# A change to a kernel

A Trainium2 kernel in Tile. Each change is traced through the code before it is run; then its result is given, and at the end why.

## The inputs

From the reference program:

~~~python
D_MODEL = 1024
BATCH = 1
SEQ = 256
DEPTH = 2
D_MIX = D_MODEL
HEAD_DIM = 64
A_HEADS = 4
A_WIDTH = A_HEADS * HEAD_DIM
A_CHUNK = 128
B_HEADS = 8
B_DK = 64
B_DV = 64
B_WIDTH = B_HEADS * B_DV
B_CONV = 4
B_CHUNK = 64
C_HEADS = 4
C_DK = 32
C_DV = 64
C_KEY = C_HEADS * C_DK
C_WIDTH = C_HEADS * C_DV
C_RANK = 16
C_TAU = 16.0
C_CHUNK = 64
D_FF = 2816
ALPHA = (2.0 * DEPTH) ** 0.25
BETA_INIT = (8.0 * DEPTH) ** -0.25
EPS = 1e-5
SPLITS = (A_WIDTH, A_WIDTH,
          3 * B_WIDTH, B_WIDTH, B_HEADS, B_HEADS,
          C_KEY, C_KEY, C_WIDTH, C_WIDTH, C_RANK)
D_IN = sum(SPLITS)
DEPTH_2 = 1
MIX_WIDTH = D_MODEL
A_WIDTH_2 = MIX_WIDTH // 2
B_WIDTH_2 = MIX_WIDTH - A_WIDTH_2
A_HEADS_2 = A_WIDTH_2 // HEAD_DIM
B_HEADS_2 = B_WIDTH_2 // (2 * HEAD_DIM)
DIL_PATTERNS = ((128, 1), (512, 4), (2048, 16))
BAND_BLOCK = 128
Q_BLOCK = 128
N_EXPERTS = 32
TOP_K = 4
D_FF_2 = D_MODEL
SWIGLU_LIMIT = 7.0
SWIGLU_ALPHA = 1.702
MOE_BLOCK = 128
RMS_EPS = 1e-6
def setup_inputs(seed=0):
    out = dict(first_inputs(seed))
    for name, value in second_inputs(seed + 1).items():
        if name != "x":
            out[name + "_2"] = value
    return out
def setup_inputs(seed=0):
    import zlib
    import numpy as np
    out = dict(_drawn_inputs(seed))
    spreads = {}
    factors = {'sgu_ln_g': 5.6,
     'sgu_ln_b': 8.0,
     'gla_gate_up': 2.705,
     'gla_gate_b': 5.015,
     'gla_norm_g': 2.787,
     'norm1_g_2': 3.433,
     'a_q_norm_g_2': 8.0,
     'a_k_norm_g_2': 8.0,
     'b_q_norm_g_2': 6.852,
     'b_k_norm_g_2': 6.672,
     'lambda_q1_2': 62.232,
     'lambda_k1_2': 200.0,
     'lambda_q2_2': 3.185,
     'diff_norm_g_2': 4.298,
     'b_router_2': 17.279,
     'b_gate_up_2': 38.856,
     'b_down_2': 48.944,
     'norm2_g_2': 2.814}
    for name, (base, spread) in spreads.items():
        noise = np.random.default_rng([zlib.crc32(name.encode()), seed]).standard_normal(out[name].shape)
        drawn = base * np.exp(spread * noise) if base else spread * noise
        out[name] = jnp.asarray(drawn.astype(out[name].dtype))
    for name, factor in factors.items():
        out[name] = (out[name] * factor).astype(out[name].dtype)
    return out
~~~

## The kernel

This version passes the check below. Parts that the changes do not touch are left out, as marked.

~~~python
import itertools
import math
from contextlib import ExitStack
import concourse.bass as bass
import concourse.tile as tile
from concourse import mybir
from concourse._compat import with_exitstack
F32 = mybir.dt.float32
F32R = mybir.dt.float32r
AF = mybir.ActivationFunctionType
OP = mybir.AluOpType
AX = mybir.AxisListType
PSUM = bass.MemoryType.PSUM
P = 128
D = 1024
KD = D // P
T = 256
# ... lines 18 to 22 left out
    for _ in steps:
# ... lines 24 to 26 left out
class Kernel:
# ... lines 28 to 32 left out
        self.raw = pool("raw", 4)
# ... lines 34 to 44 left out
    def n(self, s):
        self.uid += 1
        return f"{s}_{self.uid}"
    def bank(self, tag="m"):
        return self.ps.tile([P, 512], F32, tag="m", name=self.n("m"), bufs=4)
    def wide(self):
        return self.ps.tile([P, 2, 512], F32, tag="w", name=self.n("w"), bufs=2)
    def consts(self):
        nc, c = self.nc, self.const
        with self.tc.tile_pool(name="cscratch", bufs=1) as tmp:
            self.make_consts(tmp)
        self.xn = [self.keep.tile([P, D], F32, name=f"xn{t}") for t in range(2)]
        self.xT = self.xp.tile([P, KD, 2 * T], F32R, tag="xT", name="xT")
    def make_consts(self, tmp):
# ... lines 59 to 61 left out
        self.ident = c.tile([P, P], F32, name="ident")
        nc.vector.tensor_scalar(self.ident, io, 0.0, None, op0=OP.is_equal)
# ... lines 64 to 66 left out
    def mix_consts(self, tmp, io):
        nc, c = self.nc, self.modp
        def iota(shape, pattern, base=0, mult=0, name=None):
# ... lines 70 to 76 left out
        self.same = c.tile([P, P], F32, name="same")
        nc.vector.tensor_scalar(self.same, f64, p64, None, op0=OP.is_equal)
        self.incl = c.tile([P, P], F32, name="incl")
        nc.vector.scalar_tensor_tensor(self.incl, io, 0.0, self.same, op0=OP.is_ge, op1=OP.mult)
        self.after = c.tile([P, P], F32, name="after")
        nc.vector.scalar_tensor_tensor(self.after, io, 0.0, self.same, op0=OP.is_lt, op1=OP.mult)
# ... lines 83 to 96 left out
        self.ms = c.tile([P, 64], F32, name="ms")
        nc.vector.tensor_scalar(self.ms, fi, pm, None, op0=OP.is_gt)
# ... lines 99 to 120 left out
        r = self.raw.tile([P, 2048], F32, tag="raw", name=self.n("raw"))
# ... lines 122 to 149 left out
    def row_into(self, r, src, queue=None):
        (queue or self.nc.gpsimd).dma_start(r, bass.AP(tensor=src.tensor, offset=src.offset, ap=[[0, P], [1, src.shape[-1]]]))
    def rows(self, pool, src, width, name, queue=None):
# ... lines 153 to 174 left out
    def to_T(self, src, t, ks=range(KD), psum=None, halves=None):
        nc = self.nc
        ks = list(ks)
        for at in range(0, len(ks), 4):
# ... lines 179 to 189 left out
    def residual(self, acc, t, scale):
        for q in range(2):
            x = self.xn[t][:, q * 512 : (q + 1) * 512]
            self.nc.vector.scalar_tensor_tensor(acc[q], x, scale, acc[q], op0=OP.mult, op1=OP.add)
    def add_norm(self, pool, t, acc, eps, g, b, y):
        nc = self.nc
        st = pool.tile([P, 2, 6], F32, tag="ln_s", name=self.n("st"), bufs=2)
        for h in range(2):
            nc.vector.bn_stats(st[:, h], acc[h])
# ... lines 199 to 201 left out
        hs = [slice(h * 512, (h + 1) * 512) for h in range(2)]
        for h, s in enumerate(hs):
            nc.vector.scalar_tensor_tensor(y[:, s], acc[h], mv[:, 0:1], g[:, s], op0=OP.subtract, op1=OP.mult)
        for s in hs:
            nc.vector.scalar_tensor_tensor(self.xn[t][:, s], y[:, s], r, b[:, s], op0=OP.mult, op1=OP.add)
    def up_pieces(self, w1, w3, c, small=False):
        src = [w[:, c * 256 : (c + 1) * 256].rearrange("(k p) f -> p k f", p=P) for w in (w1, w3)]
        if small:
            return [[self.piece(s[:, :, j * P : (j + 1) * P]) for s in src] for j in range(2)]
        raw = [self.piece(s) for s in src]
        return [[r[:, :, j * P : (j + 1) * P] for r in raw] for j in range(2)]
# ... lines 213 to 215 left out
    def ffn(self, w1, w3, w2, ln_g, ln_b, defer=2, extra=2, ahead=None, then=None, hook={}, after=None):
        nc = self.nc
        NCH = D_FF // 256
        then = then or (lambda t: self.to_T(self.xn[t], t))
        ahead = ahead or self.up_ahead(w1, w3, True)
        with self.tc.tile_pool(name=self.n("ffn"), bufs=2, reuse_waits="tile") as pool:
            acc = [[self.bank() for _ in range(2)] for _ in range(2)]
            def up(c):
                halves, hl = ahead if c == 0 else (self.up_pieces(w1, w3, c), None)
                gT = pool.tile([P, 2, 2 * T], F32R, tag="gT", name=self.n("gT"), bufs=3)
                for j in range(2):
                    w = self.wide()
# ... lines 228 to 236 left out
                    nc.scalar.activation(tmp, w[:, :, T:], AF.Copy)
# ... lines 238 to 243 left out
                    nc.scalar.activation(gT[:, j, :T], gf, AF.Copy)
                    nc.vector.tensor_tensor(gT[:, j, T:], gf, gT[:, j, :T].bitcast(F32), op=OP.subtract)
                return gT
            def products(gT, j, t, q, h, l, first, stop):
                gh = gT[:, j, t * P : (t + 1) * P]
                gl = gT[:, j, T + t * P : T + (t + 1) * P]
                mm = lambda g, w, start, stop: nc.tensor.matmul(acc[t][q], g, w[:, 0, q * 512 : (q + 1) * 512], start=start, stop=stop, skip_group_check=True)
                mm(gh, h, first, False)
                mm(gh, l, False, False)
                mm(gl, h, False, stop)
            def down(c, gT):
                r = self.piece(w2[c * 256 : (c + 1) * 256, :].rearrange("(k p) f -> p k f", p=P))
                late = c >= NCH - defer
                pools = (pool, "dh", 2 * extra), (pool, "dl", 2 * extra)
                for j in range(2):
                    h, l = self.split(r[:, j : j + 1], pools=pools if c >= NCH - extra else None)
                    if late:
                        kept.append((gT, j, h, l))
                    for t in range(1 if late else 2):
                        for q in range(2):
                            products(gT, j, t, q, h, l, c == 0 and j == 0, (c in (0, NCH - 1)) and j == 1)
                        if c == 0 and j == 1:
                            self.residual(acc[t], t, 2.0 * ALPHA)
            def norm(t):
                self.add_norm(pool, t, acc[t], 4e-5, g_row, b_row, pool.tile([P, D], F32, tag="ln_y", name=self.n("y"), bufs=1))
            kept, prev = [], None
            for c in range(NCH):
                gT = up(c)
                if c == 2:
                    g_row = self.rows(pool, ln_g, D, "ln_g", nc.sync)
                    b_row = self.rows(pool, ln_b, D, "ln_b", nc.sync)
                hook.get(c, lambda: None)()
                if prev is not None:
                    down(c - 1, prev)
                prev = gT
            down(NCH - 1, prev)
# ... lines 280 to 293 left out
    def load_x(self):
        for t in range(2):
            self.nc.sync.dma_start(self.xn[t], self.a["x"][0, t * P : (t + 1) * P, :])
            self.to_T(self.xn[t], t)
    def natural_parts(self, srcs, n, q, low=None):
        r = self.raw.tile([P, 2048], F32, tag="raw", name=self.n("raw"))
        v = r[:, : 4 * n].rearrange("p (k f) -> p k f", k=4)
        at = 0
        for s in srcs:
            s = s[q * 512 : (q + 1) * 512, :].rearrange("(k p) f -> p k f", p=P)
            self.nc.sync.dma_start(v[:, :, at : at + s.shape[2]], s)
            at += s.shape[2]
        for kk in (0, 2):
            yield self.split(v[:, kk : kk + 2], low)
    def natural(self, srcs, n, parts=None):
        w, hl = self.wide(), list(parts[1]) if parts else []
        def products(ks, t):
            for k in ks:
# ... lines 312 to 316 left out
                self.nc.tensor.matmul(w[:, t, :n], xl, h, start=False, stop=(k == KD - 1))
        if parts:
            for t in range(2):
                products(range(KD), t)
# ... lines 321 to 328 left out
    def mixing_loads(self, l, pool):
# ... lines 330 to 340 left out
        for name, w in (("gdn_a_log", 8), ("gdn_dt_bias", 8), ("gla_gate_b", 128), ("gla_norm_g", 64), ("gdn_norm_g", 64),
                        ("sgu_ln_g", 256), ("sgu_ln_b", 256)):
            self.par[name] = self.rows(pool, a[name][l], w, name)
    def mixing_params(self):
        nc, par = self.nc, self.par
        b = self.bank()
        nc.tensor.transpose(b[:, :P], par["pt"], self.ident)
# ... lines 348 to 351 left out
        for h in range(4):
            nc.tensor.transpose(b[:, h * P : (h + 1) * P], ws[:, h * P : (h + 1) * P], self.ident)
        nc.vector.tensor_tensor(ws.rearrange("p (h i) -> p h i", h=4), b.rearrange("p (h i) -> p h i", h=4),
                                self.causal[:, None, :].to_broadcast([P, 4, P]), op=OP.mult)
    def mixing(self, l, ahead, after):
        nc, a, tc = self.nc, self.a, self.tc
        cols = lambda c0, c1: a["w_in"][l][:, c0:c1]
        with tc.tile_pool(name=self.n("mix"), bufs=1, reuse_waits="tile") as mp, tc.tile_pool(name=self.n("md"), bufs=1, space=bass.MemoryType.DRAM) as dp:
# ... lines 360 to 364 left out
            nc.scalar.activation(n1, w[:, :, :288], AF.Copy)
# ... lines 366 to 384 left out
            def gates():
# ... lines 386 to 389 left out
                yield
            acc = []
            def out(ks):
                acc.extend(self.wide() for _ in range(2))
                for k0 in ks:
                    for t in range(2):
                        self.to_T(self.mix[t], t, range(k0, k0 + 2))
                    yield from self.out_gemm(acc, a["w_out"][l], lambda k: self.xT[:, k], (k0,), k0 == ks[0], False, ALPHA)
# ... lines 398 to 410 left out
            def products(ks, t, qs):
                for k in ks:
                    xh, xl = (self.xT[:, k, at + t * P : at + (t + 1) * P] for at in (0, T))
                    for q in qs:
                        h, lo = (x[:, 0, q * 512 : (q + 1) * 512] for x in hl[k - 2])
                        for x, w, stop in ((xh, h, False), (xh, lo, False), (xl, h, k == 5)):
                            nc.tensor.matmul(acc[t][:, q], x, w, start=False, stop=stop, skip_group_check=True)
            def norm(t):
                self.add_norm(mp, t, [acc[t][:, 0], acc[t][:, 1]], 1e-5, g_row, b_row, self.b4("y"))
# ... lines 420 to 427 left out
            self.to_T(self.xn[0], 0)
            self.ahead = after()
            norm(1)
            self.to_T(self.xn[1], 1)
# ... lines 432 to 441 left out
    def out_gemm(self, acc, w, xT, ks, first, last, scale=None, gain=None):
        nc = self.nc
        for k0 in ks:
# ... lines 445 to 447 left out
            for j in range(2):
                h, lo = self.split(r[:, j : j + 1])
                k = k0 + j
                start, stop = first and k == ks[0], last and k == ks[-1] + 1
                closed = start and scale is not None
                for t in range(2):
                    xh = xT(k)[:, t * P : (t + 1) * P]
                    xl = xT(k)[:, T + t * P : T + (t + 1) * P]
                    mm = lambda q, x, w, start, stop: nc.tensor.matmul(acc[t][:, q], x, w[:, 0, q * 512 : (q + 1) * 512], start=start, stop=stop, skip_group_check=True)
# ... lines 457 to 460 left out
                    if closed:
                        self.residual([acc[t][:, 0], acc[t][:, 1]], t, scale)
                self.beside()
                yield
# ... lines 465 to 477 left out
    def sgu(self, cols):
# ... lines 479 to 494 left out
        yield
        for t in range(2):
# ... lines 497 to 504 left out
            yield
    def gla_cols(self, cols):
# ... lines 507 to 511 left out
        for t in range(2):
            nc.scalar.activation(vr[t][:, :256], w[:, t, :256], AF.Copy)
        return vr
    def gla(self, n1, vr):
# ... lines 516 to 521 left out
        for t in range(2):
            b = self.bank()
            nc.tensor.transpose(b[:, 0:P], n1[:, t, 16:144], self.ident)
            nc.tensor.transpose(b[:, P : 2 * P], n1[:, t, 144:272], self.ident)
            nc.tensor.transpose(b[0:32, 2 * P : 3 * P], n1[:, t, 256:288], self.ident)
            nc.scalar.activation(qkT[:, :, t], b[:, : 2 * P].rearrange("p (a i) -> p a i", a=2), AF.Copy)
            nc.scalar.activation(cgT[:, t], b[0:32, 2 * P : 3 * P], AF.Copy)
# ... lines 529 to 554 left out
        yield
# ... lines 556 to 568 left out
        yield
        S = [None] * 4
        for n in range(3):
            t, c = n // 2, n % 2
            r = slice(c * 64, c * 64 + 64)
# ... lines 574 to 580 left out
        yield
        for t in range(2):
            b = self.bank()
            for c in range(2):
                n = 2 * t + c
                r = slice(c * 64, c * 64 + 64)
                if n:
                    nc.tensor.matmul(b[r, :256], qd[:, n * 64 : n * 64 + 64], S[n], start=True, stop=False, skip_group_check=True)
                for h in range(4):
                    nc.tensor.matmul(b[r, h * 64 : h * 64 + 64], pT[r, t * 256 + h * 64 : t * 256 + h * 64 + 64], vr[t][r, h * 64 : h * 64 + 64],
                                     start=(n == 0 and h == 0), stop=True, skip_group_check=True)
            o = self.b2("go")[:, :256]
            nc.scalar.activation(o, b[:, :256], AF.Copy)
            self.gate_out(o, vr[t][:, 256:512], 4, self.mix[t][:, 768:1024])
            yield
    def conv(self, cols, b0, eng=None):
# ... lines 597 to 600 left out
        for half in range(2):
            blk = b0 + 2 * half
            r = self.piece(cols(512 + blk * P, 512 + (blk + 2) * P).rearrange("(k p) f -> p k f", p=P))
            w = self.wide()
# ... lines 605 to 608 left out
            nc.scalar.activation(pre, w[:, 0].rearrange("p (b i) -> p b i", b=2), AF.Copy)
# ... lines 610 to 616 left out
    def unit(self, x, bias):
# ... lines 618 to 628 left out
        for t in range(2):
            out.append(self.held("KQ", "KQ", 4).rearrange("p (b i) -> p b i", b=4))
            ts = slice(t * P, (t + 1) * P)
            nc.vector.tensor_tensor(out[t], x[:, :, ts], rs[:, :, ts], op=OP.mult)
        return out
    def ada_start(self):
# ... lines 635 to 638 left out
        yield
        b = self.wide()[:, 0]
        nc.tensor.transpose(b[:, :P], ct, self.ident)
# ... lines 642 to 644 left out
    def ada(self, r, pool):
        nc, a, sp = self.nc, self.a, self.modp
        if r == 0:
            yield from self.ada_start()
        m = sp.tile([P, 512], F32, name=f"mod{r}")
        br = sp.tile([P, 512], F32, tag="modt", name=f"bada{r}")
        src = a["b_ada_2"]
        nc.gpsimd.dma_start(br, bass.AP(tensor=src.tensor, offset=src.offset + r * 2048, ap=[[512, 4], [0, 32], [1, 512]]))
        acc = pool.tile([P, 4, 512], F32, tag="ada", name=self.n("ada"))
        def load(k):
            for hf in range(2):
                v = pool.tile([P, 2, 512], F32, tag="adaw", name=self.n("adaw"), bufs=4)
                c0 = r * 2048 + hf * 1024
                nc.sync.dma_start(v, a["w_ada_2"][0][k * P : (k + 1) * P, c0 : c0 + 1024].rearrange("p (j f) -> p j f", j=2))
# ... lines 659 to 661 left out
        yield
        for k in range(KD):
            if k < KD - 1:
                load(k + 1)
            for hf in range(2):
                v, o = pieces.pop(0), acc[:, 2 * hf : 2 * hf + 2]
# ... lines 668 to 671 left out
            yield
        w = self.wide()[:, 0]
        for j in range(4):
            nc.tensor.matmul(w[32 * j : 32 * j + 32, :], self.ones[:, :32], acc[:, j], start=True, stop=True, tile_position=(0, 32 * j))
        nc.vector.tensor_tensor(m, w, br, op=OP.add)
        self.mod.append(m)
        yield
    def gain_rows(self, A, name, scratch):
        self.row_into(scratch, self.a[name], self.nc.sync)
        yield
        self.nc.vector.scalar_tensor_tensor(A, A, 1.0, scratch, op0=OP.add, op1=OP.mult)
        yield
    def mod_out(self):
        self.mods = self.ctx.enter_context(self.tc.tile_pool(name="mods", bufs=1, space=bass.MemoryType.DRAM)).tile([3, 4, 512], F32, name="mods")
# ... lines 686 to 688 left out
    def mod_row(self, r, ix):
        src = self.mods[ix // 2, 2 * (ix % 2) : 2 * (ix % 2) + 2].rearrange("a f -> (a f)")
        self.nc.gpsimd.dma_start(r, bass.AP(tensor=src.tensor, offset=src.offset, ap=[[0, P], [1, D]]))
        return r
    def second_consts(self, sp):
# ... lines 694 to 698 left out
        tmp = self.raw.tile([P, 2048], F32, tag="raw", name=self.n("raw"))
# ... lines 700 to 711 left out
        for at, val in ((2.0, math.log(2.0)), (3.0, math.log(1.5))):
# ... lines 713 to 718 left out
    def mod_norm(self, t, src, A, B, h, sq, halves=None):
        nc = self.nc
        ss = self.sp.tile([P, 1], F32, tag="mn_s", name=self.n("mn_s"), bufs=2)
        nc.scalar.activation(sq, src, AF.Square, accum_out=ss)
        r = self.rstd(self.sp, ss, 1e-6, scale=1.0 / D)
        hs = [slice(q * 512, (q + 1) * 512) for q in range(2)]
        for s in hs:
            nc.vector.tensor_tensor(h[:, s], src[:, s], A[:, s], op=OP.mult)
# ... lines 727 to 729 left out
    def attention_loads(self, ap):
# ... lines 731 to 739 left out
        dg = self.rows(ap, a["diff_norm_g_2"][0], 128, "dg", nc.sync)
        self.att_par = gt, lq, dg
    def route_loads(self, pool, scratch):
        nc, a = self.nc, self.a
        wr = scratch.tile([P, KD, 32], F32, name="wr")
        nc.gpsimd.dma_start(wr, a["w_router_2"][0].rearrange("(k p) e -> p k e", p=P))
        br = self.rows(pool, a["b_router_2"][0], 32, "br")
        w = pool.tile([P, KD, 2, 32], F32R, name="wrs")
        nc.scalar.activation(w[:, :, 0], wr, AF.Copy)
        nc.vector.tensor_tensor(w[:, :, 1], wr, w[:, :, 0].bitcast(F32), op=OP.subtract)
        self.route_par = br, w.rearrange("p k s e -> p k (s e)")
    def attention(self, after_norm, scratch, ob, ahead):
        nc, a = self.nc, self.a
        with self.tc.tile_pool(name="att", bufs=1, reuse_waits="tile") as ap:
# ... lines 754 to 774 left out
            nc.tensor.transpose(b[:, :P], gt, self.ident)
# ... lines 776 to 786 left out
            def qk(i, w, col):
# ... lines 788 to 795 left out
                def turn():
                    for t in range(2):
                        b = self.bank()
                        for p in range(4):
                            nc.tensor.transpose(b[:, p * P : (p + 1) * P], sq[:, t, p * P : (p + 1) * P], self.ident)
                        nc.scalar.activation(out[:, :, t * P : (t + 1) * P], b.rearrange("p (a i) -> p a i", a=4), AF.Copy, scale=gcol[:, col : col + 1])
                return out, turn
            def values(i, v):
                w = self.natural([cols(i)], 512)
                for t in range(2):
                    nc.scalar.activation(v[t], w[:, t], AF.Copy)
                return v
            parts = ((0, slice(0, P)), (1, slice(P, 384)))
            def scores(q, k, rows, p, bias):
                b = self.bank()
                nc.tensor.matmul(b[:, 0:P], q[rows, p, 0:P], k[rows, p, 0:P], start=True, stop=True)
                nc.tensor.matmul(b[:, P:384], q[rows, p, P:T], k[rows, p, 0:T], start=True, stop=True)
# ... lines 813 to 823 left out
            def transposed(s):
                b = self.bank()
                for i in range(3):
                    nc.tensor.transpose(b[:, i * P : (i + 1) * P], s[:, i * P : (i + 1) * P], self.ident)
                eT = ap.tile([P, 384], F32, tag="eT", name=self.n("eT"), bufs=3)
                nc.scalar.activation(eT, b[:, :384], AF.Copy)
                return eT
            kept = {}
            def a_scores(p):
                for hd in (2 * p, 2 * p + 1):
                    s, den = scores(qa, ka, slice(hd % 2 * 64, hd % 2 * 64 + 64), p, self.biasA[:, hd])
                    for t, cs in parts:
                        nc.vector.tensor_scalar(s[:, cs], s[:, cs], den[:, t : t + 1], None, op0=OP.mult)
                    kept[hd] = s
            def a_values(p):
                eT = [transposed(kept[2 * p + c]) for c in range(2)]
                o = self.bank()
                for c in range(2):
                    r, hd = slice(c * 64, c * 64 + 64), 2 * p + c
# ... lines 843 to 846 left out
                nc.scalar.activation(hi, o[:, :T], AF.Copy)
                nc.vector.tensor_tensor(lo, o[:, :T], hi.bitcast(F32), op=OP.subtract)
            def b_scores(hd):
                s0, d0 = scores(qb, kb, slice(0, 64), hd, self.biasB[:, hd])
                s1, d1 = scores(qb, kb, slice(64, 128), hd, self.biasB[:, hd])
                nc.vector.tensor_scalar(d1, d1, nlam, None, op0=OP.mult)
                for t, cs in parts:
                    nc.vector.tensor_scalar(s0[:, cs], s0[:, cs], d0[:, t : t + 1], None, op0=OP.mult)
                    nc.vector.scalar_tensor_tensor(s0[:, cs], s1[:, cs], d1[:, t : t + 1], s0[:, cs], op0=OP.mult, op1=OP.add)
                kept[hd] = s0
            def b_values(hd):
# ... lines 858 to 863 left out
                oc = slice(hd * P, (hd + 1) * P)
# ... lines 865 to 870 left out
            def b_turn(t):
                b = self.bank()
                for k in range(4):
                    nc.tensor.transpose(b[:, k * P : (k + 1) * P], ob[t][:, k * P : (k + 1) * P], self.ident)
                v = b.rearrange("p (k i) -> p k i", k=4)
                hi = xT2[4][:, :, t * P : (t + 1) * P]
                nc.scalar.activation(hi, v, AF.Copy)
# ... lines 878 to 904 left out
            acc = [self.wide() for _ in range(2)]
            at((a_scores, 1)), at((a_values, 0)), at((a_scores, 2)), at((a_values, 1), (a_scores, 3))
            at((a_values, 2)), at((a_values, 3))
            drain(self.out_gemm(acc, a["w_out_2"][0], xk, (4, 6, 0), True, False, 1.0, g1))
            r = self.scaled(self.piece(a["w_out_2"][0][2 * P : 4 * P, :].rearrange("(k p) f -> p k f", p=P)), g1)
            hl = [self.split(r[:, j : j + 1]) for j in range(2)]
            for t in range(2):
                for q in range(2):
                    for k in (2, 3):
                        xh, xl = (xk(k)[:, o + t * P : o + (t + 1) * P] for o in (0, T))
                        h, lo = (x[:, 0, q * 512 : (q + 1) * 512] for x in hl[k - 2])
                        for x, w, stop in ((xh, h, False), (xh, lo, False), (xl, h, k == 3)):
                            nc.tensor.matmul(acc[t][:, q], x, w, start=False, stop=stop, skip_group_check=True)
        return acc
    def moe_consts(self):
# ... lines 920 to 922 left out
        self.before = c.tile([P, P], F32, name="before")
        nc.vector.tensor_tensor(self.before, self.causal, self.ident, op=OP.subtract)
# ... lines 925 to 927 left out
        nc.vector.tensor_reduce(self.eye32, self.ident.rearrange("p (j e) -> p e j", j=4), AX.X, OP.add)
    def route(self, mp, acc, rb):
        nc, a = self.nc, self.a
        E = 32
        br, wr = self.route_par
        halves = [self.raw2.tile([P, 4, 2 * T], F32R, tag="raw2", name=self.n("xT3")) for _ in range(2)]
# ... lines 934 to 937 left out
        for t in range(2):
            src = acc[t].rearrange("p a b -> p (a b)")
            self.mod_norm(t, src, *self.rows2, self.h2[t], rb.tile([P, D], F32, tag=f"h{t}", name=self.n("sq")), halves)
            c = self.bank()[0:64, : 2 * P]
            for k in range(KD):
                x = halves[k // 4].rearrange("p k (s t i) -> p k s t i", s=2, t=2)[:, k % 4, :, t]
                nc.tensor.matmul(c, wr[:, k], x, start=(k == 0), stop=(k == KD - 1))
            lt = mp.tile([64, 2 * P], F32, name=self.n("lT"))
            nc.scalar.activation(lt, c, AF.Copy)
            for s in range(2):
                nc.tensor.matmul(w[:, t], lt[:, s * P : (s + 1) * P], self.eye32[0:64], start=(s == 0), stop=(s == 1))
            nc.scalar.activation(self.xn[t], src, AF.Copy)
# ... lines 950 to 959 left out
        wide = lambda x: x.to_broadcast([P, 2, 4, E])
        nc.vector.tensor_tensor(one, wide(self.i64[:, None, None, :E]), wide(ixf[:, :, 0:4, None]), op=OP.is_equal)
# ... lines 962 to 969 left out
    def gates(self):
# ... lines 971 to 976 left out
        nc.vector.reciprocal(den, den)
        nc.vector.tensor_tensor(ex, ex, den[:, :, None].to_broadcast([P, 2, 4]), op=OP.mult)
        nc.vector.tensor_tensor(one, one, ex[:, :, :, None].to_broadcast([P, 2, 4, E]), op=OP.mult)
        nc.vector.tensor_reduce(self.gate, one.rearrange("p t j e -> p t e j"), AX.X, OP.add)
        c = self.bank()[:, :E]
        nc.tensor.matmul(c, self.ones, mask[:, 0], start=True, stop=False)
        nc.tensor.matmul(c, self.ones, mask[:, 1], start=False, stop=True)
        cnt = mo.tile([P, E + 1], F32, name="cnt")
        nc.vector.tensor_copy(cnt[:, :E], c)
# ... lines 986 to 998 stand in the diff
        take = lambda pool, tag: pool.tile([P, 2048], F32, tag=tag, name=self.n("rawm"))
        while True:
            yield take(self.rawE, "rawE")
            yield take(self.rawE, "rawE")
            x = self.xp.tile([P, 2, 2048], F32, tag="xT", name=self.n("rawm"))
            for i in range(2):
                yield x[:, i]
            for name in ("slotp", "slotp", "raw", "raw", "slotp", "slotp", "raw", "raw", "raw2", "raw2", "slotp", "slotp", "raw3", "raw2", "raw2"):
                yield take(getattr(self, name), name.removesuffix("p"))
# ... lines 1008 to 1014 stand in the diff
        if src is not None:
            r = self.raw.tile([P, 2048], F32, tag="raw", name=self.n("rawm"))
            v = r.rearrange("p (k f) -> p k f", k=src.shape[1])
            self.nc.sync.dma_start(v, src)
            return v
        if not self.ready:
            self.prefetch(1)
        return self.ready.pop(0)
    def gather(self, place, n):
        for t in range(2):
            self.nc.vector.tensor_tensor(self.oh[:, t, :n], self.i64[:, None, :].to_broadcast([P, n, 64]), place[t][:, :, None].to_broadcast([P, n, 64]), op=OP.is_equal)
        return self.mo2.tile([P, KD, 4 * 64], F32, tag="XT", name=self.n("XT"), bufs=1), self.oh
    def tokens(self, XT, lo, hi):
        nc = self.nc
        at = self.oh.rearrange("p t e s -> p t (e s)")
        for k0 in range(0, KD, 4):
            w = self.wide()
            wv = w.rearrange("p a (b c) -> p (a b) c", b=2)[:, :, lo:hi]
            for k in range(4):
                ks = slice((k0 + k) * P, (k0 + k + 1) * P)
                for t in range(2):
                    nc.tensor.matmul(wv[:, k], self.h2[t][:, ks], at[:, t, lo:hi], start=(t == 0), stop=(t == 1))
            nc.scalar.activation(XT[:, k0 : k0 + 4, lo:hi], wv, AF.Copy)
    def gated(self, oh, gate, n):
        G = []
        for t in range(2):
            g = self.mo2.tile([P, 4, 2, 64], F32, tag=f"G{t}", name=self.n("G"), bufs=1)
            for d in range(2):
                self.nc.gpsimd.tensor_tensor(g[:, :n, d], oh[:, t, :n], gate[t][:, :, None].to_broadcast([P, n, 64]), op=OP.mult)
            G.append(g)
        return G
    def gate_up(self, src, sel, XT):
        nc = self.nc
        gu = self.wide()
        for k in range(KD):
            r = self.moe_piece(src(k))
# ... lines 1051 to 1053 left out
                    nc.tensor.matmul(gu[c * 64 : c * 64 + 64, b], XT[:, k], r[:, 0, f0 : f0 + 512], start=(k == 0), stop=False)
        for b in range(2):
            for c in range(2):
                j = slice(32 * (2 * b + c), 32 * (2 * b + c) + 32)
                nc.tensor.matmul(gu[c * 64 : c * 64 + 64, b], sel[j], self.bgu[j], start=False, stop=True)
        g, u, s = self.mg, self.mu.pop(0), self.ms
        self.mu.append(u)
        nc.vector.tensor_scalar(g, gu[:, 0], 7.0, None, op0=OP.min)
        nc.vector.tensor_scalar(u, gu[:, 1], 7.0, -7.0, op0=OP.min, op1=OP.max)
        nc.scalar.activation(s, g, AF.Sigmoid, scale=1.702)
# ... lines 1064 to 1092 stand in the diff
                nc.tensor.matmul(acc[t][c], GT[r, t * P : (t + 1) * P], y[r, :], start=first, stop=first or last, skip_group_check=True)
# ... lines 1094 to 1099 stand in the diff
        with tc.If(most > 64):
            with tc.For_i(0, 32, 1) as e:
                have = nc.values_load(self.cnt[0:1, bass.ds(e, 1)], min_val=0, max_val=T)
                def part(r):
                    sel = mo.tile([P, 64], F32, tag="osel", name=self.n("osel"))
                    nc.vector.tensor_copy(sel, self.eye32[:, bass.ds(e, 1)].to_broadcast([P, 64]))
                    pl = mo.tile([P, 2, 1], F32, tag="opl", name=self.n("opl"))
                    gt = mo.tile([P, 2, 1], F32, tag="ogt", name=self.n("ogt"))
                    for t in range(2):
                        nc.vector.tensor_scalar(pl[:, t], self.place[:, t, bass.ds(e, 1)], -64.0 * r, None, op0=OP.add)
                        nc.vector.tensor_copy(gt[:, t], self.gate[:, t, bass.ds(e, 1)])
                    XT, oh = self.gather([pl[:, t] for t in range(2)], 1)
                    self.tokens(XT, 0, 64)
                    G = self.gated(oh, [gt[:, t] for t in range(2)], 1)
                    gu = lambda k: a["w_gate_up_2"][0][bass.ds(e, 1), k * P : (k + 1) * P, :].rearrange("o p f -> p o f")
                    dn = lambda q: a["w_down_2"][0][bass.ds(e, 1), q * 256 : (q + 1) * 256, :].rearrange("o (k p) f -> p (o k) f", p=P)
                    self.down(dn, sel, self.gate_up(gu, sel, XT[:, :, :64]), [g[:, 0] for g in G], acc, False, True)
                with tc.If(have > 64):
                    part(1)
# ... lines 1119 to 1124 stand in the diff
        L = [self.wl.tile([P, 1024], F32, tag="wl", name=self.n("wl")) for _ in range(4)]
        self.h2 = H[:2]
        self.mu = [H[2][:, 0:512], H[2][:, 512:]]
        self.aT = H[3][:, 0:512].rearrange("p (s c i) -> p s c i", s=4, c=2)
        self.GT = H[3][:, 512 : 512 + T]
        self.bgu, self.g2 = L[0][:, 0:512], L[0][:, 512:]
        self.bd = L[1][0:32, :]
        self.mg, self.ms = L[2][:, 0:512], L[2][:, 512:]
        self.oh = L[3][:, 0:512].rearrange("p (t e s) -> p t e s", t=2, e=4)
        at = 512
        for name, shape in (("one", (4, E)), ("mask", (E,)), ("gate", (E,)), ("place", (E,)), ("top", (8,))):
            n = 2 * math.prod(shape)
            x = L[3][:, at : at + n]
            setattr(self, name, x.rearrange("p (t j e) -> p t j e", t=2, j=4) if len(shape) == 2 else x.rearrange("p (t e) -> p t e", t=2))
# ... lines 1139 to 1141 left out
        nc.sync.dma_start(self.bd, a["b_down_2"][0])
        for c in range(2):
            g = self.mods[2, 2 + c]
            nc.sync.dma_start(self.g2[c * 64 : c * 64 + 64], bass.AP(tensor=g.tensor, offset=g.offset, ap=[[0, 64], [1, 512]]))
    def moe(self):
        nc, a = self.nc, self.a
        prev = G = None
        listed = lambda i: None
        sel = lambda e: self.eye32[:, e : e + 1].to_broadcast([P, 64])
        of = lambda x, e: [x[:, t, e : e + 4] for t in range(2)]
        for e in range(33):
            if e < 32:
                if e % 4 == 0:
                    XT, oh = self.gather(of(self.place, e), 4)
                    self.tokens(XT, 0, 64 if e == 0 else 256)
                    if e == 0:
                        self.gates()
                act = self.gate_up(listed, sel(e), XT[:, :, (e % 4) * 64 : (e % 4) * 64 + 64])
            if e == 0:
                self.tokens(XT, 64, 256)
# ... lines 1162 to 1181 stand in the diff
        self.load_x()
        ffn = lambda l, i, ln, **k: self.ffn(a[f"ffn{i}_w1"][l], a[f"ffn{i}_w3"][l], a[f"ffn{i}_w2"][l], a[f"ln{ln}_g"][l], a[f"ln{ln}_b"][l], ahead=self.ahead, **k)
        to_ffn = lambda l, i: lambda: self.up_ahead(a[f"ffn{i}_w1"][l], a[f"ffn{i}_w3"][l], low=nc.gpsimd)
        columns = lambda srcs, n: lambda: (None, (x for q in range(2) for x in self.natural_parts(srcs, n, q, nc.gpsimd)))
        def with_ada(r, f, *x, loads=lambda: None, **k):
            with tc.tile_pool(name=self.n("ada"), bufs=1, reuse_waits="tile") as pool:
                steps = self.ada(r, pool)
                f(*x, hook={c: lambda c=c: (next(steps, None), c == 1 and loads()) for c in range(11)}, **k)
        self.ahead = None
        for l in range(2):
            with tc.tile_pool(name=self.n("par"), bufs=1) as pool:
# ... lines 1193 to 1199 left out
        self.rawE = ctx.enter_context(tc.tile_pool(name="rawE", bufs=2, side="right", reuse_waits="tile"))
        rb = self.dense.enter_context(tc.tile_pool(name="rowp", bufs=1, side="right", reuse_waits="tile"))
        rows = lambda *ixs: [self.mod_row(rb.tile([P, D], F32, tag=f"row{i}", name=f"row{ix}"), ix) for i, ix in enumerate(ixs)]
        rows1 = rows(1, 0)
        h = [rb.tile([P, D], F32, tag=f"h{t}", name=f"h{t}") for t in range(2)]
        with tc.tile_pool(name="bias", bufs=1, side="right", reuse_waits="tile") as bp:
# ... lines 1206 to 1210 left out
            ffn(1, 2, 3, defer=2, extra=1, after=columns([a["w_in_2"][0][:, 1536:2048]], 512), then=lambda t: self.mod_norm(t, self.xn[t], *rows1, h[t], scratch()),
                hook={3: lambda: self.second_consts(bp), 5: lambda: next(gain1)})
            self.slotp = ctx.enter_context(tc.tile_pool(name="slot", bufs=6, reuse_waits="tile"))
            acc = self.attention(lambda: rows(4, 3), scratch, h, self.ahead)
        self.raw2 = ctx.enter_context(tc.tile_pool(name="raw2", bufs=4, reuse_waits="tile"))
        with tc.tile_pool(name="route", bufs=1, reuse_waits="tile") as rt:
            self.route(rt, acc, rb)
# ... lines 1218 to 1220 left out
        with tc.tile_pool(name="mo2", bufs=1, side="right", reuse_waits="tile") as self.mo2:
            self.moe()
class Gdn:
    def __init__(self, kernel):
        self.k, self.nc, self.mp, self.dp = kernel, kernel.nc, kernel.mp, kernel.dp
        self.b2, self.b4, self.bank, self.held = kernel.b2, kernel.b4, kernel.bank, kernel.held
    def gates(self, n1, dtb, nega):
# ... lines 1228 to 1252 left out
        for t in range(2):
# ... lines 1254 to 1262 left out
            nc.gpsimd.tensor_tensor(self.Fs[t], d, bc(k.ms[:, None, :], [P, 8, 64]), op=OP.mult)
            nc.gpsimd.tensor_tensor(self.Fi[t], d, bc(k.mi[:, None, :], [P, 8, 64]), op=OP.mult)
    def pairs(self, A, B, t, out):
        banks = [self.bank()[:, :256].rearrange("p (a i) -> p a i", a=4) for _ in range(2)]
        for p in range(4):
            for c in range(2):
                for h in range(2):
                    r, cs = slice(h * 64, h * 64 + 64), slice(c * 64, c * 64 + 64)
                    self.nc.tensor.matmul(banks[h][cs, p], A[t][r, p, cs], B[t][r, p, cs], start=True, stop=True)
        for h in range(2):
            self.nc.vector.tensor_tensor(out[:, h::2], banks[h], out[:, h::2], op=OP.mult)
    def triangles(self, K):
# ... lines 1275 to 1279 left out
        for t in range(2):
            Bo = self.Bo[t]
            self.pairs(K, K, t, Bo)
            bd = v8(self.b2("bd"))
            nc.vector.tensor_tensor(bd.rearrange("p h (b i) -> p h b i", b=4), Bo.rearrange("p h (b i) -> p h b i", b=4),
                                    bc(self.k.m4[:, None, :, None], [P, 8, 4, 16]), op=OP.mult)
            nc.vector.tensor_reduce(self.Bc[:, t], bd.rearrange("p h (b i) -> p h i b", b=4), AX.X, OP.add)
            nc.scalar.dma_start(self.s1[:, t * P : (t + 1) * P, :].rearrange("h p i -> p h i"), self.Bc[:, t])
            nc.gpsimd.tensor_tensor(Bo, Bo, bd, op=OP.subtract)
    def diagonal(self):
# ... lines 1290 to 1304 left out
        for w, starts in ((4, (0, 8)), (8, (0,))):
            for s in starts:
                first, second = slice(s, s + w), slice(s + w, s + 2 * w)
# ... lines 1308 to 1310 left out
                nc.vector.tensor_tensor(v, row(Q[:, first, first]), col(Bl[:, first, second]), op=OP.mult)
                nc.vector.tensor_reduce(M, v, AX.X, OP.add)
                nc.vector.tensor_tensor(v, row(M), col(Q[:, second, second]), op=OP.mult)
                nc.vector.tensor_reduce(Q[:, first, second], v, AX.X, OP.add, negate=True)
# ... lines 1315 to 1326 left out
    def natural(self, vT):
        nc, k, ea = self.nc, self.k, self.ea
        self.X, self.kd = [], []
        for t in range(2):
            X, kd = v8(self.b4("X")), v8(self.held("kd", "kd", 2))
            b = self.bank()
            for p in range(4):
                nc.tensor.transpose(b[:, p * P : (p + 1) * P], vT[:, p, t * P : (t + 1) * P], k.ident)
            nc.scalar.activation(X[:, :, 0:64], v8(b), AF.Copy)
            b = self.bank()
            for p in range(4):
                nc.tensor.transpose(b[:, p * P : (p + 1) * P], self.K[t][:, p], k.ident)
# ... lines 1339 to 1342 left out
    def expand(self, m, t):
        E = self.b4("E").rearrange("p (h i) -> p h i", h=8)
# ... lines 1345 to 1347 left out
    def solve(self, rest):
        nc, X = self.nc, self.X
        NT, z = [], []
        for t in range(2):
            E = self.expand(1, t)
# ... lines 1353 to 1359 left out
            nc.scalar.activation(NT[t][64:128, :, 64:128], v8(b)[64:128], AF.Copy)
# ... lines 1361 to 1363 left out
        for step in range(3):
            for t in range(2):
                for q in range(2):
                    b = self.bank()
                    bv = b.rearrange("p (h i) -> p h i", h=4)
                    hs = slice(4 * q, 4 * q + 4)
# ... lines 1370 to 1374 left out
        for t in range(2):
            E = self.expand(0, t)
# ... lines 1377 to 1380 left out
            nc.scalar.activation(self.Ut[t], b, AF.Copy)
# ... lines 1382 to 1386 left out
            nc.scalar.activation(self.WT[t], b.rearrange("p (a i) -> p a i", a=4), AF.Copy)
            rest()
    def scan(self, rest):
        nc, mp, ea = self.nc, self.mp, self.ea
        Sbd = [self.b2("Sbd").rearrange("p (a i) -> p a i", a=4) for _ in range(2)]
# ... lines 1392 to 1394 left out
        for n in range(4):
            t, c = n // 2, n % 2
            r = slice(c * 64, c * 64 + 64)
# ... lines 1398 to 1404 left out
            if n < 3:
# ... lines 1406 to 1410 left out
                for h in range(2):
                    hr = slice(h * 64, h * 64 + 64)
# ... lines 1413 to 1442 left out
def kernel(**inputs):
# ... lines 1444 to 1449 left out
    arrays, args = {}, {}
    for name in _INS:
        a = _np.ascontiguousarray(inputs[name])
        arrays[f"in_{name}_dram"] = a
        args[name] = nc.dram_tensor(f"in_{name}_dram", a.shape, _mybir.dt.from_np(a.dtype), kind="ExternalInput").ap()
    outs = []
    for i, (shape, dtype) in enumerate(_OUTS):
        dt = _mybir.dt.from_np(_np.dtype(dtype))
        outs.append(nc.dram_tensor(f"out_{i}_dram", shape, dt, kind="ExternalOutput").ap())
    with _tile.TileContext(nc) as tc:
        hybrid_stack_kernel(tc, args, outs[0])
# ... lines 1461 to 1463 left out
~~~

## The check

Each version is built for the chip and then run in the instruction-level simulator with its race detector on. The run must end, and the outputs must be finite and agree with the reference within bounds. A version can fail by a data race, a semaphore race, a deadlock, NaN or inf, wrong values, a read of memory that it has not written, or a refusal by the build. The simulator fills memory that was never written with NaN and refuses most reads of bytes that still belong to an earlier tile. Tile gives a tile its slot at its first write; tiles of one tag take their slots in the order in which the code first writes them, while other ready work may be reordered; a deadlock over slots is found when the kernel is built. The race detector takes semaphore waits and drains, with what follows from them, as order. Queue order serves between TensorE's matmuls and transposes, except in the row-tile case below; on another engine it does not order a compute instruction's write after an earlier compute instruction's read, whatever the distance. It also counts as data races, when nothing orders them, two engines on one PSUM bank and 32-partition quadrant, reads included; two matmuls from different row tiles of one tiling mode into one bank and quadrant; and two Pool instructions in which different Q7 cores both read or both write the same 16 partitions, the cores being counted from each operand's start partition. A wait on an engine's compute instruction covers its earlier compute instructions. Most reads of SBUF or PSUM bytes last written under another tensor's name are refused, padding included.

## Change 1, to the kernel above

~~~diff
--- before.py
+++ after.py
@@ -986,13 +986,16 @@
         nc.vector.tensor_reduce(cnt[:, E:], cnt[:, :E], AX.X, OP.max)
         self.cnt = mo.tile([P, E + 1], mybir.dt.int32, name="cnti")
         nc.vector.tensor_copy(self.cnt, cnt)
+    LAST = (0, 256), (256, 256), (512, 256), (768, 128), (896, 128)
     def moe_order(self):
         gu, dn = self.a["w_gate_up_2"][0], self.a["w_down_2"][0]
         for e in range(33):
             if e < 32:
                 yield from (gu[e][k * P : (k + 1) * P, :].rearrange("(o p) f -> p o f", p=P) for k in range(KD))
-            if e:
+            if 0 < e < 32:
                 yield from (dn[e - 1][q * 256 : (q + 1) * 256, :].rearrange("(k p) f -> p k f", p=P) for q in range(4))
+        for c0, n in self.LAST:
+            yield dn[31][:, c0 : c0 + n].rearrange("(k p) f -> p k f", p=P)
     def slot(self, shape=(P, 2048), dtype=F32):
         return self.slotp.tile(list(shape), dtype, tag="slot", name=self.n("slot"))
     def moe_slots(self):
@@ -1008,7 +1011,7 @@
     def prefetch(self, n, queue=None):
         for _ in range(n):
             src, r = next(self.order), next(self.slots)
-            v = r.rearrange("p (k f) -> p k f", k=src.shape[1])
+            v = r[:, : src.shape[1] * src.shape[2]].rearrange("p (k f) -> p k f", k=src.shape[1])
             (queue or self.nc.sync).dma_start(v, src)
             self.ready.append(v)
     def moe_piece(self, src):
@@ -1064,29 +1067,35 @@
         nc.vector.scalar_tensor_tensor(u, u, 1.0, g, op0=OP.add, op1=OP.mult)
         nc.vector.tensor_tensor(u, u, s, op=OP.mult)
         return u
-    def down(self, src, sel, act, G, acc, first, last):
+    def down_parts(self, act):
         nc = self.nc
         td = self.wide()
         for s in range(4):
             nc.tensor.transpose(td[:, 0, s * P : (s + 1) * P], act[:, s * P : (s + 1) * P], self.ident)
-        aT = self.aT
-        nc.scalar.activation(aT, td[:, 0].rearrange("p (s c i) -> p s c i", s=4, c=2), AF.Copy)
+        nc.scalar.activation(self.aT, td[:, 0].rearrange("p (s c i) -> p s c i", s=4, c=2), AF.Copy)
+        return self.aT, td[:, 1]
+    def turned(self, G):
+        nc = self.nc
+        tg = self.wide()
+        for t in range(2):
+            nc.tensor.transpose(tg[:, 0, t * P : (t + 1) * P], G[t].rearrange("p d s -> p (d s)"), self.ident)
+        nc.scalar.activation(self.GT, tg[:, 0, :T], AF.Copy)
+        return self.GT
+    def down(self, src, sel, act, G, acc, first, last=False):
+        nc = self.nc
+        aT, td = self.down_parts(act)
         for q in range(4):
             r = self.moe_piece(src(q))
             for j in range(2):
                 k = 2 * q + j
                 for c in range(2):
-                    nc.tensor.matmul(td[c * 64 : c * 64 + 64, 1], aT[:, k % 4, k // 4], r[:, j, c * 512 : (c + 1) * 512],
+                    nc.tensor.matmul(td[c * 64 : c * 64 + 64], aT[:, k % 4, k // 4], r[:, j, c * 512 : (c + 1) * 512],
                                      start=(k == 0), stop=False)
         for c in range(2):
-            nc.tensor.matmul(td[c * 64 : c * 64 + 64, 1], sel[0:32], self.bd[:, c * 512 : (c + 1) * 512], start=False, stop=True)
+            nc.tensor.matmul(td[c * 64 : c * 64 + 64], sel[0:32], self.bd[:, c * 512 : (c + 1) * 512], start=False, stop=True)
         y = self.ms
-        nc.vector.tensor_tensor(y, td[:, 1], self.g2, op=OP.mult)
-        tg = self.wide()
-        for t in range(2):
-            nc.tensor.transpose(tg[:, 0, t * P : (t + 1) * P], G[t].rearrange("p d s -> p (d s)"), self.ident)
-        GT = self.GT
-        nc.scalar.activation(GT, tg[:, 0, :T], AF.Copy)
+        nc.vector.tensor_tensor(y, td, self.g2, op=OP.mult)
+        GT = self.turned(G)
         for t in range(2):
             for c in range(2):
                 r = slice(c * 64, c * 64 + 64)
@@ -1094,6 +1103,31 @@
         if first:
             for t in range(2):
                 self.residual(acc[t], t, 1.0)
+    def down_last(self, sel, act, G, acc):
+        nc, y = self.nc, self.ms
+        aT, td = self.down_parts(act)
+        GT = self.turned(G)
+        o = [self.rawE.tile([P, 2048], F32, tag="rawE", name=self.n("out")) for _ in range(2)]
+        for c0, n in self.LAST:
+            r = self.moe_piece(None)
+            c = c0 // 512
+            rows, f = slice(c * 64, c * 64 + 64), slice(c0 - c * 512, c0 - c * 512 + n)
+            for k in range(KD):
+                nc.tensor.matmul(td[rows, f], aT[:, k % 4, k // 4], r[:, k], start=(k == 0), stop=False, skip_group_check=True)
+            nc.tensor.matmul(td[rows, f], sel[0:32], self.bd[:, c0 : c0 + n], start=False, stop=True, skip_group_check=True)
+            nc.vector.tensor_tensor(y[rows, f], td[rows, f], self.g2[rows, f], op=OP.mult)
+            for t in range(2):
+                nc.tensor.matmul(acc[t][c][:, f], GT[rows, t * P : (t + 1) * P], y[rows, f], start=False, stop=True, skip_group_check=True)
+            self.leave(acc, o, c, f)
+    def leave(self, acc, o, c, f):
+        nc = self.nc
+        cs = slice(c * 512 + f.start, c * 512 + f.stop)
+        for t in range(2):
+            if t:
+                nc.scalar.activation(o[t][:, cs], acc[t][c][:, f], AF.Copy)
+            else:
+                nc.vector.tensor_copy(o[t][:, cs], acc[t][c][:, f])
+            nc.sync.dma_start(self.out[0, t * P : (t + 1) * P, cs], o[t][:, cs])
     def overflow(self, acc):
         nc, tc, a, mo = self.nc, self.tc, self.a, self.mo2
         most = nc.values_load(self.cnt[0:1, 32:33], min_val=0, max_val=T)
@@ -1119,6 +1153,9 @@
                 with tc.If(have > 128):
                     part(2)
                     part(3)
+            o = [self.raw.tile([P, 2048], F32, tag="raw", name=self.n("out")) for _ in range(2)]
+            for c in range(2):
+                self.leave(acc, o, c, slice(0, 512))
     def moe_tiles(self):
         nc, a, E = self.nc, self.a, 32
         H = [self.wh.tile([P, 1024], F32, tag="wh", name=self.n("wh")) for _ in range(4)]
@@ -1162,20 +1199,15 @@
             if e == 1:
                 acc = [[self.bank() for _ in range(2)] for _ in range(2)]
             if e:
-                self.down(listed, sel(e - 1), prev, [g[:, (e - 1) % 4] for g in G], acc, e == 1, e == 32)
+                args = sel(e - 1), prev, [g[:, (e - 1) % 4] for g in G], acc
+                if e < 32:
+                    self.down(listed, *args, e == 1)
+                else:
+                    self.down_last(*args)
             if e < 32 and e % 4 == 0:
                 G = self.gated(oh, of(self.gate, e), 4)
             prev = act
         self.overflow(acc)
-        for t in range(2):
-            o = self.rawE.tile([P, 2048], F32, tag="rawE", name=self.n("out"))
-            for c in range(2):
-                cs = slice(c * 512, (c + 1) * 512)
-                if c:
-                    nc.scalar.activation(o[:, cs], acc[t][c], AF.Copy)
-                else:
-                    nc.vector.tensor_copy(o[:, cs], acc[t][c])
-                nc.sync.dma_start(self.out[0, t * P : (t + 1) * P, cs], o[:, cs])
     def run(self):
         tc, nc, a, ctx = self.tc, self.nc, self.a, self.ctx
         self.moe_consts()
~~~

### Trace

1. The hunks in order.
 - `moe_order`: a new `LAST` table. Expert 31's four row pieces of `w_down_2` become five column pieces of widths 256, 256, 256, 128, 128.
 - `prefetch`: the view takes only `r[:, : src.shape[1] * src.shape[2]]`.
 - `down` is split into `down_parts` (tag `w`, `self.aT`) and `turned` (tag `w`, `self.GT`); `td` becomes the view `td[:, 1]`, and `last` gets a default.
 - `down_last` is new: two `rawE` tiles `o`, five pieces, and matmuls into parts of `td` and of the four `acc` banks.
 - `leave` is new: acc columns to `o`, then a DMA to `self.out`.
 - `overflow`: under `most > 64`, two `raw` tiles and a second output store.
 - `moe`: calls `down_last` at e = 32; the output loop at the end goes.

2. Piece shapes. The gate/up pieces are `[128, 1, 2048]`, so 1 * 2048 = 2048 columns. The row pieces of `dn` are `[128, 2, 1024]`, again 2048. A `LAST` piece is `dn[31][:, c0:c0+n]` as `(k p) f -> p k f`: `[128, 8, n]`, so 2048 columns for n = 256 and 1024 for n = 128. The rearranged view has exactly the shape of `src` each time, and a reader of `r[:, k]` sees n written columns. Closed by the slice in `prefetch`.

3. Order of pieces against consumers. For e = 0 the generator gives 8 gate/up pieces. For e = 1..31 it gives 8 gate/up and then 4 down pieces of e-1. At e = 32 `if 0 < e < 32` is false, and the five column pieces follow. `moe` at e = 1 calls `gate_up` (8 pops) and then `down` (4 pops); at e = 32 it calls only `down_last` (5 pops). The sequences agree. Total: 256 + 31 * 4 + 5 = 385 pieces, one more than the former 384. `moe_slots` is `while True`, so it does not run out.

4. Which memory the last five pieces get. One trip of `moe_slots` gives `rawE`, `rawE`, `x[:, 0]`, `x[:, 1]`, then the listed names: slotp, slotp, raw, raw, slotp, slotp, raw, raw, raw2, raw2, slotp, slotp, raw3, raw2, raw2, which is 15. A trip is 19 pieces, and nothing stands between `def moe_slots` and `while True` but `take`. Numbered from 0, the last five pieces are 380 to 384, and 380 = 20 * 19. So piece 380 is `rawE`, 381 is `rawE`, 382 and 383 are the halves of one `xT` tile, and 384 is `slotp`. The previous `rawE` pieces are 361 and 362, consumed long before.

5. Does the new `o` share a tag with live pieces? `down_last` makes `o = [self.rawE.tile([P, 2048], F32, tag="rawE", ...) for _ in range(2)]`, and the pool has `bufs=2`. A tile takes its slot at its first write, so the order of first writes decides.
 - `moe_piece(None)` runs `if not self.ready: self.prefetch(1)` and pops one. Pieces primed before the loop (the priming calls are left out) are consumed first; afterwards each piece's DMA is written into the program at its own `moe_piece` call. The visible bodies of `moe`, `down` and `down_last` hold no other `prefetch`. Lines 1051 to 1053 in `gate_up` are left out, yet the matmul under them is indented three levels beyond `for k`, which fits two loop headers and the definition of `f0`.
 - Trip 1 of `LAST`, (0, 256): piece 380's DMA first-writes a `rawE` tile and takes the slot of piece 361. Then come the matmuls, the multiply, the acc matmuls and `leave(acc, o, 0, slice(0, 256))`. `nc.vector.tensor_copy(o[0][:, 0:256], ...)` first-writes `o[0]`, which takes the slot of piece 362. `nc.scalar.activation(o[1][:, 0:256], ...)` first-writes `o[1]`, which takes the slot of piece 380, whose eight matmul readers precede that write and can finish.
 - Trip 2, (256, 256): `moe_piece(None)` takes piece 381, again `rawE`. Its DMA is the next first write of the tag. Both slots now belong to `o[0]` and `o[1]`.

6. Can either `o` be released before piece 381 is loaded? A release depends on all accessors of the tile. Trip 2's own `leave` writes `o[0][:, 256:512]` and `o[1][:, 256:512]`, and trips 3 to 5 write columns up to 1024. Trip 2's writes read `acc[t][0][:, 256:512]` after the matmul with `y[rows, f]`; that `y` is computed from `td[rows, f]`; that is accumulated by matmuls reading `r[:, k]` of piece 381. The cycle: piece 381's DMA needs a slot, which needs the last access of `o[0]` or `o[1]`, which needs piece 381. Reordering of ready work does not help, as first writes of one tag stay in code order: 380, `o[0]`, `o[1]`, 381.

7. Does priming alter this? If a priming call takes N pieces early, the first N pops come from `ready` and later pops are on demand, with the same index into both generators. Escape would need piece 381 to be written before `o`, meaning the queue still held it at piece 380's pop. Each pop removes one and nothing printed refills until `ready` is empty, so this would need a primed count of 382 or more, against pools of few buffers. The fallback `prefetch(1)` would then be almost pointless. In the former code pieces 380 and 381 were both consumed before the output's `rawE` tiles were written, so no such cycle existed there.

8. PSUM in `down_last`. For (256, 256), `start=(k == 0)` clears written-bits for the whole bank of `td[:, 1]` on quadrants 0 and 1. The Trainium skill's PSUM page says that only bits are cleared, not data, and the first group, columns 0 to 255, is already complete with its bias matmul. The second group's later matmuls find their bits set and add. For c = 1 the rows are 64 to 127, other quadrants. The acc matmuls use `start=False` on banks whose bits earlier experts set. No value fault here.

9. Tag `w` has two buffers. At e = 32 there is no `gate_up`; `down_parts` takes one and `turned` the other, and `tg` ends with the copy to `GT`. `td` lives to the end of the five trips and no further `wide()` comes before `overflow`. Closed.

10. Operands and `y`. `y = self.ms`, last read by `nc.vector.tensor_tensor(u, u, s, ...)` in `gate_up`, while `act` lies in `mu`. `self.g2[rows, f]` holds the gate row for c on rows c*64 onward, matching c0. `self.bd[:, c0 : c0 + n]` is 32 rows, matching `sel[0:32]`. ScalarE and VectorE read PSUM and write fp32 SBUF, and the store is an SP DMA. All legal.

11. `overflow`. Its call passes `False, True`, which still bind to `first` and `last`. The two `raw` tiles are first written after every listed piece, and the second store repeats the same DRAM range, a dependency that Tile tracks. Nothing fails here before step 6.

12. Weighing. The shapes, piece order, PSUM groups and operands close. The two output tiles hold both `rawE` slots from the first column piece to the last, while the second column piece needs one of those slots. The wait is circular on every schedule, and a slot deadlock is found when the kernel is built, so a deadlock is forecast ahead of any run. The remaining doubt is the left-out priming calls.

Verdict before the run: it deadlocks (chance of passing: 5 in 100).

### Result

The version deadlocked.

~~~text
DeadlockException: Deadlock detected!
Tile rawm_2606_15090 (needed by I-15091, InstDMACopy from kernel.py::1015) is waiting for a slot of tag 'rawE' of pool 'rawE' (bufs=2); all of that tag's slots are held by out_2603_15070, out_2604_15071.
If the tiles on a line above must be live at the same time, raise bufs= for their tag or give some of them another tag.
  line 1491, in kernel: with _tile.TileContext(nc) as tc:
~~~

## Trying a fix

Steps 5 and 6 found this: `rawm_2606` is piece 381, and `out_2603` and `out_2604` are the two `o` tiles filling `rawE`. A repair must put `o` outside the last pieces' tags; `raw2` has four buffers, and neither those pieces nor `overflow` take any.

~~~diff
--- before.py
+++ after.py
@@ -1108,5 +1108,5 @@
         aT, td = self.down_parts(act)
         GT = self.turned(G)
-        o = [self.rawE.tile([P, 2048], F32, tag="rawE", name=self.n("out")) for _ in range(2)]
+        o = [self.raw2.tile([P, 2048], F32, tag="raw2", name=self.n("out")) for _ in range(2)]
         for c0, n in self.LAST:
             r = self.moe_piece(None)
~~~

The last `raw2` pieces are 373, 374, 378 and 379, all consumed before `down_last`, so both `o` tiles find slots that their readers release. Pieces 380 and 381 then have `rawE` to themselves. The width equals that of the `raw2` pieces, so no space is added. The build had stopped before the simulator, so a race or value fault in the interleaved PSUM groups or the conditional second store could still show; steps 8 to 11 make that unlikely. Chance of passing: 83 in 100.

The patched version passed the check.

The pass confirms that four `raw2` buffers hold both output tiles through the five column pieces; it does not show whether the `most > 64` branch ran, and the patched version was not run on a chip. The patch cures the circular wait and gives up no part of the change: the column pieces and the early stores stay. The printed code shows no second place to mend. The try's "must" is too strict: a third buffer for `rawE`, where memory has room for it, would also end the wait, since piece 381 could then take the slot of piece 380.

## Why change 1 failed

The deciding rule is Tile's: tiles of one tag share its `bufs` slots, and a slot returns only after every accessor of its tile. The message confirms it, and the pass bears it out. Before the change, the position of the output loop after `self.overflow(acc)` protected these lines: no listed load followed the output's first writes.

On a chip. The build stops while the instructions are being ordered, so no program exists and nothing reaches a chip.

The trace in hindsight. The forecast was right, and by the real cause. Steps 3 to 6 decided it, and their count holds: 32 * 8 + 31 * 4 + 5 = 385 pieces, 19 to a trip. One detail of step 10 is false: before `down_last`, `self.ms` is last read not by the multiply in `gate_up` but by the `acc` matmuls of `down` at e = 31, which runs after that `gate_up` and also uses `self.ms` as `y`. Tile tracks that dependency, so the forecast is not affected. Step 7 rested on the left-out priming calls, and step 5 partly on the left-out lines of `gate_up`; the message settles both, since the load still found the slots taken by the output tiles. Steps 8 to 10 named no second fault, and the patched version, which keeps the `LAST` pieces, passed.

To carry over. When a tile that lives through a loop shares its tag with the loop's streamed loads, find which later load next takes a slot of that tag, and whether some slot of the tag can come free without that load.
